# A change to a kernel

A Trainium2 kernel in Tile. Each change is traced through the code before it is run; then its result is given, and at the end why.

## The inputs

From the reference program:

~~~python
D_MODEL = 1024
BATCH = 1
SEQ = 128
DEPTH = 2
DEC_BATCH = 1
DEC_SEQ = 512
PAST_LEN = 128
GRID_W = 64
N_AH_LAYERS = (DEPTH + 1) // 2
N_ML_LAYERS = DEPTH // 2
A_HEADS = 4
A_KV_HEADS = 2
A_GROUP = A_HEADS // A_KV_HEADS
A_HEAD_DIM = 128
A_Q = A_HEADS * A_HEAD_DIM
A_KV = A_KV_HEADS * A_HEAD_DIM
Q_BLOCK = 128
ROPE_THETA = 10000.0
HY_CH = D_MODEL // 2
HY_BANDS = 8
HY_EMB = 1 + 2 * HY_BANDS
HY_W = 64
HY_TARGET = 1e-2
HY_FAST_PCT = 0.3
HY_SLOW_PCT = 1.5
HY_MAX_DECAY = math.log(HY_TARGET) / HY_FAST_PCT
HY_MIN_DECAY = math.log(HY_TARGET) / HY_SLOW_PCT
AH_IN = A_Q + 2 * A_KV + 3 * HY_CH
AH_OUT = A_Q + HY_CH
ML_HEADS = 8
ML_HEAD_DIM = D_MODEL // ML_HEADS
ML_W = ML_HEADS * ML_HEAD_DIM
ML_IN = 4 * ML_W + 4 * ML_HEADS
ML_CHUNK = 64
D_FF = 2816
NORM_EPS = 1e-6
NEG_BIG = -1e30
kernel_name = 'hybrid_diffusion_step'
~~~

The reference program's inputs, by name, type and shape:

~~~text
x_prompt: float32 [1, 128, 1024]
x_sample: float32 [1, 512, 1024]
cache_attn_k: float32 [1, 1, 128, 2, 128]
cache_attn_v: float32 [1, 1, 128, 2, 128]
state_mlstm_C: float32 [1, 1, 2, 8, 128, 128]
state_mlstm_n: float32 [1, 1, 2, 8, 128]
state_mlstm_m: float32 [1, 1, 2, 8]
c: float32 [1, 1024]
c_ctx: float32 [1024]
w_mod: float32 [2, 1024, 6144]
b_mod: float32 [2, 6144]
norm_mix_pre: float32 [2, 1024]
norm_mix_post: float32 [2, 1024]
norm_ffn_pre: float32 [2, 1024]
norm_ffn_post: float32 [2, 1024]
ffn_w_up: float32 [2, 1024, 5632]
ffn_conv_w: float32 [2, 3, 5632]
ffn_conv_b: float32 [2, 5632]
ffn_w_down: float32 [2, 2816, 1024]
ah_w_in: float32 [1, 1024, 2560]
ah_w_out: float32 [1, 1024, 1024]
attn_q_norm: float32 [1, 128]
attn_k_norm: float32 [1, 128]
hy_conv_w: float32 [1, 3, 1536]
hy_conv_b: float32 [1, 1536]
hy_w1: float32 [1, 17, 64]
hy_b1: float32 [1, 64]
hy_w2: float32 [1, 64, 64]
hy_b2: float32 [1, 64]
hy_w3: float32 [1, 64, 1024]
hy_b3: float32 [1, 1024]
hy_sin_freq: float32 [1, 2, 64]
hy_skip: float32 [1, 512]
ml_w_in: float32 [1, 1024, 4128]
ml_b_gates: float32 [1, 32]
ml_conv_w: float32 [1, 3, 2048]
ml_conv_b: float32 [1, 2048]
ml_head_norm: float32 [1, 1024]
ml_w_out: float32 [1, 1024, 1024]
~~~

## The kernel

This version passes the check below. Parts that the changes do not touch are left out, as marked.

~~~python
import math
from contextlib import ExitStack
import numpy as np
import concourse.bass as bass
import concourse.tile as tile
from concourse import mybir
from concourse._compat import with_exitstack
F32 = mybir.dt.float32
FR = mybir.dt.float32r
I32 = mybir.dt.int32
AF = mybir.ActivationFunctionType
ALU = mybir.AluOpType
AX = mybir.AxisListType
P = 128
D = 1024
KT = D // P
LS, LP = 512, 128
T = LS + LP
NTT = T // P
# ... lines 20 to 22 left out
HALVES = ((0, 1, 2), (3, 4))
# ... lines 24 to 27 left out
HC = 512
HE = 17
HW = 64
# ... lines 31 to 35 left out
for _name, _w in (
    ("g_mix0", 8), ("g_ffn0", 8), ("g_mix1", 8), ("g_ffn1", 8),
    ("fw0", 132), ("fb0", 44), ("fw1", 132), ("fb1", 44),
    ("hw", 36), ("hb", 12), ("hskip", 4),
    ("mw", 48), ("mb", 16), ("mnorm", 8), ("gb", 1), ("m0", 1),
    ("c", 16), ("hf0", 1), ("hb1", 1), ("hf1", 1), ("hb2", 1),
    ("idst", 40), ("comb", 2), ("bm0", 48), ("bm1", 48),
):
    VEC[_name] = (_n, _n + _w)
    _n += _w
NV = _n
def bc(ap, shape):
# ... lines 48 to 53 stand in the diff
        self.last = {}
        self.sides = []
        self.ready = set()
        self.cap = {"mm": 3, "aux": 2}
        self.slots = {k: [0.0] * n for k, n in self.cap.items()}
        self.fin = 0.0
        self.cold = 4500.0
        self.after = None
    @property
    def clock(self):
# ... lines 64 to 75 left out
    def avail(self, aps):
        t = 0.0
        for ap in aps:
            nm, bl = self.blocks(ap)
            w = self.wrote.get(nm)
            if w:
                t = max([t] + [w[q] for q in bl if q in w])
        return t
    def issue(self, eng, cost, outs, ins, lat=0.0):
        t = max(self.t[eng], self.avail(ins) + self.LAT)
        for o in outs + [i for i in ins if str(i.space) == bass.MemoryType.PSUM]:
            x = self.last.get(o.name)
            if x is not None and x[1] != eng:
# ... lines 89 to 101 left out
                w[q] = f
        for o in list(outs) + list(ins):
            x = self.last.get(o.name)
            if x is None or x[0] < f:
                self.last[o.name] = (f, eng)
# ... lines 107 to 116 stand in the diff
    def step(self, s):
        keep, self.fin = self.fin, 0.0
        s[2] = ()
        try:
            d = next(s[1])
        except StopIteration:
            self.sides = [x for x in self.sides if x is not s]
            self.fin = keep
            return
        s[0] = max(self.fin, s[0])
        if self.after is not None:
            s[0], self.after = max(self.clock, self.after), None
        if isinstance(d, (list, str)):
            s[2] = d
        elif d is not None:
            s[0] = self.clock + d
        self.fin = keep
    def pump(self):
        while True:
# ... lines 136 to 146 left out
        assert w is not None, [(x[1].__name__, x[2]) for x in self.sides]
        self.step(self.sides[n])
    def until(self, t):
        self.pump()
        while True:
            w, n = self.first()
            if w is None or w >= max(t, self.clock):
                return
            self.step(self.sides[n])
    def need(self, keys):
        for k in keys:
            while k not in self.ready:
                self.advance()
# ... lines 160 to 171 left out
    def gave(self, kind, ap):
        self.slots[kind].append(self.last[ap.name][0])
class Lane:
    def __init__(self, od, engine, key):
        self.od, self.engine, self.key = od, engine, key
# ... lines 177 to 190 left out
    def __getattr__(self, op):
        f = getattr(self.engine, op)
        def call(*args, **kw):
# ... lines 194 to 211 left out
            self.od.issue(self.key, self.cost(op, outs, ins), outs, ins)
            LOG.append((r.ins.name, self.key, self.od.t[self.key]))
# ... lines 214 to 217 left out
class Task:
    def __init__(self, run, src=None, prep=None, hold=False, keys=()):
        self.run, self.src, self.prep, self.hold, self.keys = run, src, prep, hold, keys
        self.w = None
class Bunch:
    def __init__(self, nc, od):
        self.tensor = nc.tensor
        self.vector, self.scalar = Lane(od, nc.vector, "DVE"), Lane(od, nc.scalar, "ACT")
        self.gpsimd, self.sync = Lane(od, nc.gpsimd, "POOL"), Lane(od, nc.sync, "SP")
@with_exitstack
def hybrid_step(ctx: ExitStack, tc: tile.TileContext, A: dict, O: dict):
    od = Order()
    nc = Bunch(tc.nc, od)
# ... lines 231 to 239 stand in the diff
    def const(shape, name, src=None, dt=F32):
        t = cst.tile(shape, dt, tag=name, name=name)
        if src is not None:
            nc.sync.dma_start(t, src)
        return t
    def page(name, dt=F32):
        return pp.tile([P, 648], dt, tag="pg", name=name)
    def row(name, dt=F32):
        return rp.tile([P, D], dt, tag="row", name=name)
    def small(name, n, dt=F32):
        return sp.tile([P, 8], dt, tag="sm", name=name)[:, :n]
    def mm(name):
        t = mmp.tile([P, 1024], F32, tag="mm", name=name)
        od.got("mm", t)
        return t
    def aux(name):
        t = auxp.tile([P, 512], F32, tag="aux", name=name)
        od.got("aux", t)
        return t
    def MM(out, lhsT, rhs, start=True, stop=True):
        r = nc.tensor.matmul(out, lhsT, rhs, start=start, stop=stop)
        n = 1
        for d in rhs.shape[1:]:
            n *= d
        t = max(107.0, n / 2.4 + 2.5)
        t = t if rhs.dtype == FR else max(214.0, 4 * n / 2.4 + 5.0)
        od.issue("PE", t, [out], [lhsT, rhs], 100.0)
        LOG.append((r.ins.name, "PE", od.t["PE"]))
    def TR(out, in_, idn=None):
        r = nc.tensor.transpose(out, in_, ident if idn is None else idn)
        od.issue("PE", 107.0, [out], [in_], 100.0)
        LOG.append((r.ins.name, "PE", od.t["PE"]))
# ... lines 272 to 275 left out
    def V(name, i=0, n=1, p0=0, p1=P):
        o = VEC[name][0]
        return vec[p0:p1, o + i : o + i + n]
    def split(h, l, src):
        nc.scalar.copy(h, src)
        nc.vector.tensor_tensor(l, src, h.bitcast(F32), op=ALU.subtract)
    def rsqrt(ss, n, scale, name, eps=EPS):
        v, y, a = small(name + "v", n), small(name + "y", n), small(name + "a", n)
        nc.vector.tensor_scalar(v, ss, scale, eps, op0=ALU.mult, op1=ALU.add)
        nc.vector.tensor_scalar(a.bitcast(I32), v.bitcast(I32), 1, None, op0=ALU.logical_shift_right)
        nc.vector.tensor_scalar(y.bitcast(I32), a.bitcast(I32), -1, RSQ, op0=ALU.mult, op1=ALU.add)
        for _ in range(3):
# ... lines 288 to 291 left out
    SPLIT3 = ((0, 0), (1, 0), (0, 1))
    def mm3(out, lhs, rhs, first=True, last=True):
# ... lines 294 to 305 left out
    def fm_task(src, act, name, evac, needs=()):
        def run(w):
            od.need(needs)
            od.take("mm")
            ps = mm(name)
            yield from fm_part(ps, w, act, 0)
            yield from fm_part(ps, w, act, 1)
            evac(ps[:, P : P + T])
            od.gave("mm", ps)
        return Task(run, src)
    def fm_head(specs, act, needs_a, needs_b):
        st = [None] * len(specs)
        def early(n):
            def run(w):
                od.need(needs_a)
                od.take("mm")
                st[n] = (mm(specs[n][1]), w)
                yield from fm_part(st[n][0], w, act, 0)
            return Task(run, specs[n][0], hold=True)
        def late(n):
            def run(_):
                od.need(needs_b)
                ps, w = st[n]
                yield from fm_part(ps, w, act, 1)
                specs[n][2](ps[:, P : P + T])
                od.gave("mm", ps)
                release()
            return Task(run)
# ... lines 334 to 358 stand in the diff
        w = lambda t: V(wname, t * nm + m)
        nc.scalar.activation(z[:, 0:T], ps, AF.Identity, bias=V(bname, m), scale=w(1))
        for a, b in ((0, LS), (LS, T)):
            nc.vector.scalar_tensor_tensor(
# ... lines 363 to 366 left out
    cs = const([P, KT, 4], "cs", dt=FR)
    sc = const([P, 16], "sc")
    nc.scalar.activation(sc, V("c", 0, 16), AF.Tanh, scale=0.5)
    nc.vector.scalar_tensor_tensor(sc, sc, 1.0, V("c", 0, 16), op0=ALU.add, op1=ALU.mult)
    nc.vector.tensor_scalar(sc, sc, 0.5, None, op0=ALU.mult)
    split(cs[:, :, 0:4:2], cs[:, :, 1:4:2], sc.rearrange("p (k s) -> p k s", s=2))
    mods = {}
    def mod_shift(l, s, pt, bias):
        m = const([P, KT, 2], f"mod_{l}{s}")
# ... lines 376 to 378 left out
        src = m if bias else pt3
# ... lines 380 to 385 left out
        mods[l, s] = m
        od.ready.add(("mod", l, s))
    def mod_early(l, s):
        st = {}
        def finish():
            r = st["r"]
            yield
            yield "aux"
            pt = aux(f"modt{l}{s}")
            for k in range(KT):
                MM(pt[:, 2 * k : 2 * k + 2], r[0:5, k * P : (k + 1) * P], V("comb", 0, 2, 0, 5))
            mod_shift(l, s, pt, False)
        def make(n, k):
            def run(w):
                if k == 0:
                    od.take("aux")
                    st["acc"] = aux(f"mod{l}{s}{n}")
                acc = st["acc"]
                od.until(od.avail(w))
                for j in range(2):
                    for q in range(2):
                        MM(acc[0:4, :], cs[:, 2 * k + j, :], w[q][:, j * 512 : j * 512 + 512],
                           k == 0 and j == 0 and q == 0, k == 3 and j == 1 and q == 1)
                if k == 3:
                    if n == 0:
                        st["r"] = row(f"modr{l}{s}")
                        nc.sync.dma_start(st["r"][4:5, :], A["b_mod"][l : l + 1, s * D : (s + 1) * D])
                    nc.scalar.copy(st["r"][0:4, n * 512 : n * 512 + 512], acc[0:4, :])
                    od.gave("aux", acc)
                    if n == 1:
                        od.spawn(finish())
                yield
# ... lines 418 to 425 stand in the diff
                yield "aux"
                pt = aux(f"modt{l}{s}")
                for k in range(KT):
                    for g in range(2):
                        MM(pt[:, 2 * k + g : 2 * k + g + 1], acc[g][:, k * P : (k + 1) * P], ones[:, 0:1])
                mod_shift(l, s, pt, True)
                return
            gain = row(f"modn{l}{s}")
            src = A["post_mix" if s == 2 else "post_ffn"][l : l + 1, :]
            nc.sync.dma_start(gain, src.broadcast_to([P, D]))
            for g in range(2):
                t = row(f"gate{l}{s}{g}")
                nc.sync.dma_start(t[0:1, :], A["b_mod"][l : l + 1, s * D : (s + 1) * D])
                for n in range(2):
                    c = slice(n * 512, n * 512 + 512)
                    yield "aux"
                    pb = aux(f"modb{l}{s}{g}{n}")
                    MM(pb, ones, acc[g][:, c], True, False)
                    MM(pb, ones[0:1, :], t[0:1, c], False, True)
                    nc.vector.tensor_tensor(t[:, c], pb, gain[:, c], op=ALU.mult)
# ... lines 446 to 480 stand in the diff
            else:
                nc.scalar.mul(xn[i], xs[i], r[:, j : j + 1])
        yield [("mod", l, s), ("mod", l, s + 1)]
        sh, gs = mods[l, s], mods[l, s + 1]
        for i in tiles:
            g = 0 if i < 4 else 1
            tk = slice(i * P, (i + 1) * P)
            od.side_after(xn[i])
            for b in range(2):
                yield "aux"
                ps = aux(f"{name}t{i}{b}")
                for q in range(4):
                    k = 4 * b + q
                    TR(ps[:, q * P : (q + 1) * P], xn[i][:, k * P : (k + 1) * P])
                y = page(f"{name}y{i}{b}")
                for q in range(4):
                    k = 4 * b + q
                    t = slice(q * P, (q + 1) * P)
                    nc.vector.tensor_scalar(y[:, t], ps[:, t], gs[:, k, g : g + 1], sh[:, k, g : g + 1],
                                            op0=ALU.mult, op1=ALU.add)
                od.gave("aux", ps)
                for q in range(4):
                    k = 4 * b + q
                    split(act[k][0][:, tk], act[k][1][:, tk], y[:, q * P : (q + 1) * P])
                yield 0
            od.ready.add((key, l, i))
    def boundary(pss, tiles, l, s, xs, nxt, name, key):
# ... lines 508 to 534 stand in the diff
    C3 = pi2 - C1 - C2
    PIB = float(np.nextafter(np.float32(np.pi), np.float32(0)))
    def sin_arg(ps, fname, bname, name):
        x = page(name + "x")[:HW, :T]
        k = page(name + "k")[:HW, :T]
        nc.vector.tensor_scalar(x, ps, V(bname, 0, 1, 0, HW), V(fname, 0, 1, 0, HW), op0=ALU.add, op1=ALU.mult)
# ... lines 541 to 546 left out
    def block(b):
        if b == 4:
            return slice(LS, T)
        t0 = (b // 2) + 2 * P * (b % 2)
        return slice(t0, t0 + 2 * P - 1, 2)
    hy = {}
# ... lines 553 to 573 stand in the diff
        src, wt = z[:HE], w[:HE, 0:HW]
        for n, (fn, bn) in enumerate((("hf0", "hb1"), ("hf1", "hb2"))):
            yield "mm"
            ps = mm(f"hyp{n}")
            MM(ps[:HW, 0:512], wt, src[:, 0:512])
            MM(ps[:HW, 512:T], wt, src[:, 512:T])
            x = sin_arg(ps[:HW, 0:T], fn, bn, f"hys{n}")
            od.gave("mm", ps)
            h = page(f"hyh{n}")
            nc.scalar.activation(h[:HW, :T], x, AF.Sin)
            src, wt = h[:HW], w[:HW, HW : 2 * HW]
# ... lines 585 to 587 left out
        c = slice(0, HC)
# ... lines 589 to 609 left out
        for ft in range(2):
            gc, gs = row(f"gc{ft}"), row(f"gs{ft}")
            yield from forward(ft, hs, hd, c, gc, gs, f"g{ft}")
            G.append((gc, gs))
        gp = row("gp")
        yield "mm"
        ps = mm("gpp")
        for q, s_ in enumerate((hs[4], hd[4])):
            MM(ps[:, q * 512 : q * 512 + 512], hy["dfp"][:, q * P : (q + 1) * P], s_[:, c])
        nc.scalar.copy(gp, ps)
        od.gave("mm", ps)
        hy["G"], hy["gp"] = G, gp
        od.ready.add("G")
    vx, vt, yv, mix = {}, {}, {}, {}
    def gated_value(i, z1, zv):
        vx[i] = page(f"vx{i}")
        nc.vector.tensor_tensor(vx[i][:, 0:T], z1[:, 0:T], zv[:, 0:T], op=ALU.mult)
        if not vt:
# ... lines 628 to 640 stand in the diff
        for q in range(2):
            nc.sync.dma_start(hy["dfi"][q], A["idft_s"][q])
        hy["dip"] = page("dip")
        nc.sync.dma_start(hy["dip"][:, 0:256], A["idft_p"])
# ... lines 645 to 677 stand in the diff
            nc.gpsimd.tensor_tensor(tq, vp[:, 512:1024], gp[:, v : v + 512], op=ALU.mult)
            nc.vector.tensor_tensor(yp[n], yp[n], tq, op=op)
        yield
        pend = None
        for hf in range(2):
            cols = slice(hf * 256, hf * 256 + 256)
            ab = [page(f"ab{hf}{q}")[:, 0:512] for q in range(4)]
            for ft in range(2):
                C, S = page(f"vc{ft}{hf}")[:, 0:512], page(f"vs{ft}{hf}")[:, 0:512]
                yield from forward(ft, vt, vt, cols, C, S, f"v{ft}{hf}")
# ... lines 688 to 696 left out
                a, b = slice(0, 256), slice(256, 512)
                o = slice(ft * 256, ft * 256 + 256)
                nc.vector.tensor_tensor(ab[0][:, o], m1[:, a], m1[:, b], op=ALU.add)
                nc.vector.tensor_tensor(ab[2][:, o], m1[:, a], m1[:, b], op=ALU.subtract)
                nc.vector.tensor_tensor(ab[1][:, o], C[:, a], C[:, b], op=ALU.subtract)
                nc.vector.tensor_tensor(ab[3][:, o], C[:, a], C[:, b], op=ALU.add)
                yield
            if hf == 0:
# ... lines 705 to 712 stand in the diff
        nc.gpsimd.tensor_tensor(vx[i][:, 0:T], z[:, 0:T], vx[i][:, 0:T], op=ALU.mult)
        mix[4 + i] = vx[i]
        od.ready.add(("mix", 4 + i))
    at = {}
    def attn_setup():
        at["rope"] = page("rope")[:, 0:512].rearrange("p (i a b) -> p i a b", i=4, a=2)
        nc.sync.dma_start(at["rope"], A["rope"])
        at["qkg"] = row("qkg")[:, 0:768].rearrange("p (a b) -> p a b", a=6)
        nc.sync.dma_start(at["qkg"], A["qk_gain"])
        at["T"] = [page(f"qkT{h}") for h in range(NH + 2)]
        at["kc"] = const([P, 2 * P], "kc", A["cache_kT"])
        at["vv"] = [page(f"vv{i}") for i in range(3)]
        at["v"] = [at["vv"][i // 2][:, (i % 2) * 256 : (i % 2) * 256 + 256] for i in range(6)]
        nc.sync.dma_start(at["v"][5], A["cache_v"])
# ... lines 727 to 732 stand in the diff
        ss = small(f"qss{i}", 6)
        nc.vector.tensor_reduce(ss, n3, axis=AX.X, op=ALU.add)
        r = rsqrt(ss, 6, 1.0 / DH, f"qn{i}")
        nc.vector.tensor_tensor(n3, six(ps[:, 0:768]), bc(r.unsqueeze(2), [P, 6, P]), op=ALU.mult)
        if i == 4:
            nc.sync.dma_start(O["new_v"], at["v"][i])
        od.gave("mm", ps)
        yield
        nc.vector.tensor_tensor(n3, n3, at["qkg"], op=ALU.mult)
        if i == 4:
            nc.sync.dma_start(O["new_k"], sq[:, 512:768])
        else:
            t = six(page(f"qrt{i}")[:, 0:384])
            u = six(page(f"qru{i}")[:, 0:384])
            c = bc(at["rope"][:, i, 0, :].unsqueeze(1), [P, 6, 64])
            s = bc(at["rope"][:, i, 1, :].unsqueeze(1), [P, 6, 64])
# ... lines 749 to 769 left out
    def scores(kv, i, a):
        h, nm = 2 * kv + a, f"{2 * kv + a}{i}"
        tk = slice(i * P, (i + 1) * P)
        nk = 5 if i < 4 else 1
        ps = mm(f"s{nm}")
# ... lines 775 to 788 left out
    def attend():
        units = [(kv, i, a) for kv in range(2) for i in range(NTT) for a in range(2)]
        pth, seen = {}, {}
        def transposed(u, p):
            kv, i, a = u
            nk = 5 if i < 4 else 1
            pt = mm(f"pt{kv}{i}{a}")
            for b in range(nk):
                TR(pt[:, b * P : (b + 1) * P], p[:, b * P : (b + 1) * P])
            pth[u] = page(f"pt{kv}{i}{a}")
            nc.scalar.copy(pth[u][:, 0 : nk * P], pt[:, 0 : nk * P])
            od.gave("mm", pt)
        def values(u):
            kv, i, a = u
            nk = 5 if i < 4 else 1
            h, tk = 2 * kv + a, slice(i * P, (i + 1) * P)
            po = aux(f"po{kv}{i}{a}")
            for b in range(nk):
                v = at["v"][(b if b < 4 else 5) if i < 4 else 4]
                MM(po[:, 0:P], v[:, kv * P : (kv + 1) * P], pth[u][:, b * P : (b + 1) * P], b == 0, b == nk - 1)
            del pth[u]
            if h not in mix:
                mix[h] = page(f"mx{h}")
            nc.scalar.copy(mix[h][:, tk], po[:, 0:P])
            od.gave("aux", po)
# ... lines 814 to 823 stand in the diff
            nc.vector.reciprocal(rr, su)
            nc.vector.tensor_scalar(p, p, rr, None, op0=ALU.mult)
            yield
            yield "mm"
            transposed(u, p)
# ... lines 829 to 836 stand in the diff
        cur = {}
        for half in halves:
            c0, c1 = half[0] * P, half[-1] * P + P
            def prep(k, c0=c0, c1=c1, name=name):
                hh, hl = page(f"{name}h{k}{c0}", FR), page(f"{name}l{k}{c0}", FR)
                split(hh[:, 0 : c1 - c0], hl[:, 0 : c1 - c0], mix[order[k]][:, c0:c1])
                cur[c0, k] = hh, hl
            r += tm_tasks(
                lambda k, i, c0=c0: [x[:, i * P - c0 : i * P - c0 + P] for x in cur[c0, k]],
                lambda k: A[wname][order[k] * P : (order[k] + 1) * P, :], KT, half, f"{name}{half[0]}",
                lambda ps, t: od.spawn(boundary(ps, t, l, 2, xs, nxt(), f"{name}p{t[0]}", "af")),
                prep=prep, needs=lambda k, n=len(half): [key(q) for q in range(KT)] if n == 3 else [key(k)])
        return r
    def act_keys(tag, l, tiles):
        return [(tag, l, i) for i in tiles]
    def up_specs(l, act, hid):
# ... lines 853 to 863 left out
                hid[j] = page(f"hid{l}{j}")
                nc.gpsimd.tensor_tensor(hid[j][:, 0:T], st.pop(j)[:, 0:T], v[:, 0:T], op=ALU.mult)
            return f
        for j in range(NJ):
# ... lines 868 to 891 stand in the diff
                hh, hl = page(f"hh{l}{k}{c0}", FR), page(f"hl{l}{k}{c0}", FR)
                split(hh[:, 0 : c1 - c0], hl[:, 0 : c1 - c0], hid[k][:, c0:c1])
                cur[c0, k] = hh, hl
            ts += tm_tasks(
                lambda k, i, c0=c0: [x[:, i * P - c0 : i * P - c0 + P] for x in cur[c0, k]],
                lambda k: A["w_down"][l, k * P : (k + 1) * P, :], NJ, half, f"dn{l}{half[0]}",
                lambda ps, t: od.spawn(boundary(ps, t, l, 5, xs, nxt and nxt(), f"f{l}p{t[0]}", "am")),
                prep=prep)
        return ts
    class Lazy:
        def __init__(self, name):
            self.name, self.t = name, None
        def __call__(self):
            if self.t is None:
# ... lines 906 to 988 left out
        ps = aux("wsp")
# ... lines 990 to 1019 left out
    def head_mix(h):
# ... lines 1021 to 1024 left out
        ps = mm(f"vT{h}")
# ... lines 1026 to 1033 left out
        ps = mm(f"kT{h}")
# ... lines 1035 to 1045 left out
        ps = mm(f"ST{h}")
# ... lines 1047 to 1054 left out
        for d in range(2):
# ... lines 1056 to 1058 left out
            lhs = bc(sel[:, g : g + 1], [104, P])
# ... lines 1060 to 1131 left out
        ss = small(f"hss{h}", 5)
# ... lines 1133 to 1142 left out
        ps = mm(f"hT{h}")
# ... lines 1144 to 1149 left out
    tasks = []
    act0 = Lazy("a0")
    tasks += mod_early(0, 0) + mod_early(0, 1)
    zz = {}
    def u_spec(m):
        def f(ps):
            z = conv(ps, "hw", "hb", m, 12, f"zh{m}")
            zz[m] = z
            if m >= 8:
                od.spawn(gated_value(m - 8, zz.pop(m - 4), zz.pop(m)))
                if m == 11:
                    od.spawn(hyena_rest())
            elif m < 4:
                od.spawn(hy_out(m, zz.pop(m)))
        return (A["w_u"][m], f"u{m}", f)
    def hyena_rest():
        yield [("vt", i) for i in range(4)]
        yield from long_conv()
    ms = [x for i in range(4) for x in (4 + i, 8 + i)]
    k0, k1 = act_keys("am", 0, HALVES[0]), act_keys("am", 0, HALVES[1])
# ... lines 1170 to 1176 stand in the diff
    def begin_attn(_):
        attn_setup()
        yield
# ... lines 1180 to 1194 stand in the diff
        yield
    tasks.append(Task(consts1))
    hsp = [x for h in range(NMH) for x in head_specs(h)]
    hsp = [(A["w_gate"], "gates", gates)] + hsp
# ... lines 1199 to 1206 stand in the diff
    def fin_n(_):
# ... lines 1208 to 1214 stand in the diff
    def issue(n):
        while state["dma"] < min(n, len(wt_tasks)):
            t = wt_tasks[state["dma"]]
            t.raw = rw.tile([P, 1024], F32, tag="raw", name=f"wr{state['dma']}")
            three = len(t.src.shape) == 3
            nc.sync.dma_start(t.raw.rearrange("p (j c) -> p j c", j=2) if three else t.raw, t.src)
            state["dma"] += 1
    def prefetch():
        n = state["cur"]
        while state["split"] < len(wt_tasks) and state["live"] < BUFS:
            q = state["split"]
            t = wt_tasks[q]
            if q <= n:
                od.need(t.keys)
# ... lines 1229 to 1244 stand in the diff
        state["live"] -= 1
        prefetch()
    state["cur"] = 0
    hy["z"], hy["w"], hy["w3"] = page("hyz"), page("hyw"), row("hyw3")
    nc.sync.dma_start(hy["z"][:HE, :T], A["hy_z"])
    nc.sync.dma_start(hy["w"][:HE, 0:HW], A["hy_w1"])
    nc.sync.dma_start(hy["w"][:HW, HW : 2 * HW], A["hy_w2"])
    nc.sync.dma_start(hy["w3"][: HW + 1, :], A["hy_w3"])
    issue(3)
    hy["dft"] = [row(f"dft{q}") for q in range(2)]
    hy["dfp"] = page("dftp")
    od.spawn(filters())
    def load_filters():
        for q in range(2):
            nc.sync.dma_start(hy["dft"][q], A["dft_s"][q])
        nc.sync.dma_start(hy["dfp"][:, 0:256], A["dft_p"])
        yield
    def prologue_x():
        junk = row("junk")
# ... lines 1264 to 1278 stand in the diff
            release()
    od.drain()
def _consts():
    f64 = np.float64
    out = {"ident": np.eye(P, dtype=np.float32)}
    def parts(n, t, f, sc=1.0):
        a = 2.0 * np.pi * (f[:, None] + 0.5) * t[None, :] / n
        return np.cos(a) * sc, np.sin(a) * sc
# ... lines 1287 to 1290 left out
    for par in range(2):
        c_, s_ = parts(1024, 2 * p + par, f)
        for comp, m in enumerate((c_, s_)):
            for q in range(2):
                s[q, :, par * 2 + comp, :] = m[:, q * P : (q + 1) * P].T
                iv[q, :, par * 2 + comp, :] = m[q * P : (q + 1) * P, :] / 512.0
# ... lines 1297 to 1319 left out
    row = np.repeat(np.arange(LS // 64), 64).astype(np.float32)
# ... lines 1321 to 1335 left out
def _layout(i):
    f = np.float32
    A = _consts()
    A["x"] = np.concatenate([i["x_sample"][0], i["x_prompt"][0]], 0)
    def tiles(w):
# ... lines 1341 to 1409 left out
def kernel(**inputs):
# ... lines 1411 to 1414 left out
    A = {k: nc.dram_tensor(f"in_{k}", a.shape, mybir.dt.from_np(a.dtype), kind="ExternalInput").ap()
# ... lines 1416 to 1430 left out
~~~

## The check

Each version is built for the chip and then run in the instruction-level simulator with its race detector on. The run must end, and the outputs must be finite and agree with the reference within bounds. A version can fail by a data race, a semaphore race, a deadlock, NaN or inf, wrong values, a read of memory that it has not written, or a refusal by the build. The simulator fills memory that was never written with NaN and refuses most reads of bytes that still belong to an earlier tile. Tile gives a tile its slot at its first write; tiles of one tag take their slots in the order in which the code first writes them, while other ready work may be reordered; a deadlock over slots is found when the kernel is built. The race detector takes semaphore waits and drains, with what follows from them, as order. Queue order serves between TensorE's matmuls and transposes, except in the row-tile case below; on another engine it does not order a compute instruction's write after an earlier compute instruction's read, whatever the distance. It also counts as data races, when nothing orders them, two engines on one PSUM bank and 32-partition quadrant, reads included; two matmuls from different row tiles of one tiling mode into one bank and quadrant; and two Pool instructions in which different Q7 cores both read or both write the same 16 partitions, the cores being counted from each operand's start partition. A wait on an engine's compute instruction covers its earlier compute instructions. Most reads of SBUF or PSUM bytes last written under another tensor's name are refused, padding included.

## Change 1, to the kernel above

~~~diff
--- before.py
+++ after.py
@@ -48,6 +48,7 @@
     return ap.broadcast_to(list(shape))
 class Order:
     LAT = 125.0
+    SLACK = 1000.0
     def __init__(self):
         self.t = dict.fromkeys(("PE", "DVE", "ACT", "POOL", "SP"), 0.0)
         self.wrote = {}
@@ -107,10 +108,12 @@
         self.fin = max(self.fin, f)
     def side_after(self, *aps):
         self.after = self.avail(aps)
-    def spawn(self, gen, after=()):
-        self.sides.append([max(self.clock, self.avail(after)), gen, ()])
+    def spawn(self, gen, after=(), low=False):
+        self.sides.append([max(self.clock, self.avail(after)), gen, (), low])
     def when(self, s):
         r = s[2]
+        if s[3] and not r:
+            return max(s[0], self.t["DVE"] - self.SLACK, self.t["ACT"] - self.SLACK)
         if isinstance(r, str):
             return max(s[0], min(self.slots[r])) if self.slots[r] else None
         return s[0] if all(k in self.ready for k in r) else None
@@ -231,9 +234,10 @@
     ctx.enter_context(tc.manual_schedule())
     cst = ctx.enter_context(tc.tile_pool(name="cst", bufs=1))
     wp = ctx.enter_context(tc.tile_pool(name="wp", bufs=3))
-    rw = ctx.enter_context(tc.tile_pool(name="rw", bufs=4))
+    rw = ctx.enter_context(tc.tile_pool(name="rw", bufs=3))
+    mw = ctx.enter_context(tc.tile_pool(name="mw", bufs=3))
     rp = ctx.enter_context(tc.tile_pool(name="rp", bufs=11))
-    pp = ctx.enter_context(tc.tile_pool(name="pp", bufs=45))
+    pp = ctx.enter_context(tc.tile_pool(name="pp", bufs=42))
     sp = ctx.enter_context(tc.tile_pool(name="sp", bufs=24))
     mmp = ctx.enter_context(tc.tile_pool(name="mmp", bufs=3, space=bass.MemoryType.PSUM))
     auxp = ctx.enter_context(tc.tile_pool(name="auxp", bufs=2, space=bass.MemoryType.PSUM))
@@ -334,25 +338,37 @@
         return [early(n) for n in range(len(specs))] + [late(n) for n in range(len(specs))]
     def tm_tasks(lhs, src, nk, tiles, name, finish, prep=None, needs=lambda k: (), single=False):
         pss = {}
+        held = {}
+        def step(k, i, w):
+            a = lhs(k, i)
+            od.until(od.avail(list(w) + list(a)))
+            for q, (x, y) in enumerate(SPLIT3):
+                for n in range(2):
+                    s = slice(n * 512, n * 512 + 512)
+                    MM(pss[i][:, s], a[x], w[y][:, s], k == 0 and q == 0, k == nk - 1 and q == 2)
         def make(k):
             def run(w):
                 od.need(needs(k))
+                held[k] = w
+                if k == nk - 2:
+                    yield
+                    return
                 for i in tiles:
                     if k == 0:
                         od.take("mm")
                         pss[i] = mm(f"{name}_{i}")
-                    a = lhs(k, i)
-                    od.until(od.avail(list(w) + list(a)))
-                    for q, (x, y) in enumerate(SPLIT3):
-                        for n in range(2):
-                            s = slice(n * 512, n * 512 + 512)
-                            MM(pss[i][:, s], a[x], w[y][:, s], k == 0 and q == 0, k == nk - 1 and q == 2)
+                    if k == nk - 1:
+                        step(k - 1, i, held[k - 1])
+                        yield
+                    step(k, i, w)
                     if k == nk - 1 and single:
                         finish(pss[i], i)
                     yield
-                if k == nk - 1 and not single:
-                    finish(dict(pss), tiles)
-            return Task(run, src(k), prep=None if prep is None else (lambda: prep(k)), keys=needs(k))
+                if k == nk - 1:
+                    release()
+                    if not single:
+                        finish(dict(pss), tiles)
+            return Task(run, src(k), prep=None if prep is None else (lambda: prep(k)), keys=needs(k), hold=k == nk - 2)
         return [make(k) for k in range(nk)]
     def conv(ps, wname, bname, m, nm, name):
         z = page(name)
@@ -418,8 +434,7 @@
             src = A["w_mod"][l, k * 256 : (k + 1) * 256, s * D + n * 512 : s * D + n * 512 + 512]
             return Task(run, src.rearrange("(j p) c -> p j c", p=P))
         return [make(n, k) for n in range(2) for k in range(4)]
-    def mod_tasks(l, s, keys=()):
-        acc = []
+    def mod_section(l, s):
         def finish():
             yield
             if s not in (2, 5):
@@ -446,35 +461,46 @@
                     od.gave("aux", pb)
                 mods[l, s, g] = t
             od.ready.add(("mod", l, s))
-        def make(k):
-            def go(w):
-                if k == 0:
-                    od.need(keys)
-                    acc.extend(row(f"acc{l}{s}{g}") for g in range(2))
-                    nc.vector.tensor_scalar(acc[0], w, sc[:, 0:1], None, op0=ALU.mult)
-                    nc.scalar.mul(acc[1], w, sc[:, 1:2])
-                else:
-                    c = sc[:, 2 * k : 2 * k + 2]
-                    nc.vector.scalar_tensor_tensor(acc[0], w, c[:, 0:1], acc[0], op0=ALU.mult, op1=ALU.add)
-                    nc.scalar.mul(w, w, c[:, 1:2])
-                    nc.gpsimd.tensor_tensor(acc[1], acc[1], w, op=ALU.add)
-                if k == KT - 1:
-                    od.spawn(finish(), acc)
-            return Task(None, A["w_mod"][l, k * P : (k + 1) * P, s * D : (s + 1) * D], prep=go, keys=keys)
-        return [make(k) for k in range(KT)]
+        def load(k):
+            w = mw.tile([P, D], F32, tag="mw", name=f"mw{l}{s}{k}")
+            nc.sync.dma_start(w, A["w_mod"][l, k * P : (k + 1) * P, s * D : (s + 1) * D])
+            return w
+        w = [load(0), load(1)]
+        acc = [row(f"acc{l}{s}{g}") for g in range(2)]
+        for k in range(KT):
+            if k + 2 < KT:
+                w.append(load(k + 2))
+            od.side_after(w[k])
+            yield
+            c = sc[:, 2 * k : 2 * k + 2]
+            if k == 0:
+                nc.vector.tensor_scalar(acc[0], w[k], c[:, 0:1], None, op0=ALU.mult)
+                nc.scalar.mul(acc[1], w[k], c[:, 1:2])
+            else:
+                nc.vector.scalar_tensor_tensor(acc[0], w[k], c[:, 0:1], acc[0], op0=ALU.mult, op1=ALU.add)
+                nc.scalar.mul(w[k], w[k], c[:, 1:2])
+                nc.gpsimd.tensor_tensor(acc[1], acc[1], w[k], op=ALU.add)
+        od.spawn(finish(), acc)
+    def mod_chain(sections, keys):
+        yield list(keys)
+        for l, s in sections:
+            yield from mod_section(l, s)
+    def spawn_mods(*sections, keys=()):
+        def run(_):
+            od.spawn(mod_chain(sections, keys), low=True)
+            yield
+        return Task(run)
     def new_act(name):
         return [(page(f"{name}h{k}", FR), page(f"{name}l{k}", FR)) for k in range(KT)]
-    def pre_norm(xs, tiles, l, s, act, name, key, junk=None):
+    def pre_norm(xs, tiles, l, s, act, name, key, xn):
         n = len(tiles)
         ss = small(name + "ss", n)
-        xn = {}
         for j, i in enumerate(tiles):
-            xn[i] = row(f"{name}n{i}") if junk is None else junk
             nc.scalar.activation(xn[i], xs[i], AF.Square, accum_out=ss[:, j : j + 1])
-            if junk is not None:
-                xn[i] = xs[i]
         yield
         r = rsqrt(ss, n, 1.0 / D, name)
+        if l == 0 and s == 0:
+            xn = xs
         for j, i in enumerate(tiles):
             if j % 2:
                 nc.vector.tensor_scalar(xn[i], xs[i], r[:, j : j + 1], None, op0=ALU.mult)
@@ -508,27 +534,27 @@
         n = len(tiles)
         ss = small(name + "ss", n)
         t = {}
+        if nxt is not None and tiles[0]:
+            yield [(key, l + (s == 5), i) for i in range(tiles[0])]
+        BF = mybir.dt.bfloat16
+        junk = page(name + "j").bitcast(BF)[:, 0:D]
         for j, i in enumerate(tiles):
             t[i] = row(f"{name}t{i}")
-            nc.scalar.activation(t[i], pss[i], AF.Square, accum_out=ss[:, j : j + 1])
-            if xs[i] is None:
-                xs[i] = row(f"x{i}")
-                nc.sync.dma_start(xs[i], A["x"][i * P : (i + 1) * P, :])
+            nc.scalar.copy(t[i], pss[i])
+            od.gave("mm", pss[i])
+            nc.scalar.activation(junk, t[i], AF.Square, accum_out=ss[:, j : j + 1])
         yield
         r = rsqrt(ss, n, 1.0 / D, name)
         yield [("mod", l, s)]
         for j, i in enumerate(tiles):
-            nc.vector.scalar_tensor_tensor(t[i], pss[i], r[:, j : j + 1], mods[l, s, 0 if i < 4 else 1],
+            nc.vector.scalar_tensor_tensor(t[i], t[i], r[:, j : j + 1], mods[l, s, 0 if i < 4 else 1],
                                            op0=ALU.mult, op1=ALU.mult)
-            od.gave("mm", pss[i])
-        for i in tiles:
             nc.vector.tensor_tensor(xs[i], xs[i], t[i], op=ALU.add)
             if nxt is None:
                 nc.sync.dma_start(O["y"][i * P : (i + 1) * P, :], xs[i])
         if nxt is None:
             return
-        yield
-        yield from pre_norm(xs, tiles, l + (s == 5), 3 if s == 2 else 0, nxt, name + "n", key)
+        yield from pre_norm(xs, tiles, l + (s == 5), 3 if s == 2 else 0, nxt, name + "n", key, t)
     pi2 = 2.0 * math.pi
     C1 = 6.28125
     C2 = float(np.float32(np.float32(pi2 - C1) // 2.0**-22 * 2.0**-22))
@@ -553,21 +579,23 @@
     def forward(ft, src_c, src_s, cols, C, S, name):
         n = cols.stop - cols.start
         for comp, src, dst in ((0, src_c, C), (1, src_s, S)):
-            yield "mm"
-            ps = mm(f"{name}f{comp}")
+            one = n <= 256
+            yield "aux" if one else "mm"
+            ps = (aux if one else mm)(f"{name}f{comp}")
+            w = 256 if one else 512
             for par in range(2):
                 for q in range(2):
                     o = (par * 2 + comp) * 256 + ft * P
-                    MM(ps[:, par * 512 : par * 512 + n], hy["dft"][q][:, o : o + P],
+                    MM(ps[:, par * w : par * w + n], hy["dft"][q][:, o : o + P],
                        src[par * 2 + q][:, cols], q == 0, q == 1)
             t = page(f"{name}o{comp}")[:, 0:n]
-            nc.scalar.copy(t, ps[:, 512 : 512 + n])
+            nc.scalar.copy(t, ps[:, w : w + n])
             nc.vector.tensor_tensor(dst[:, 0:n], ps[:, 0:n], t, op=ALU.add)
             if comp == 0:
                 nc.vector.tensor_tensor(dst[:, n : 2 * n], ps[:, 0:n], t, op=ALU.subtract)
             else:
                 nc.vector.scalar_tensor_tensor(dst[:, n : 2 * n], ps[:, 0:n], -1.0, t, op0=ALU.mult, op1=ALU.add)
-            od.gave("mm", ps)
+            od.gave("aux" if one else "mm", ps)
             yield
     def filters():
         z, w, w3 = hy["z"], hy["w"], hy["w3"]
@@ -628,13 +656,14 @@
             for b in range(5):
                 vt[b] = page(f"vt{b}")
         yield
-        yield "mm"
-        ps = mm(f"vxt{i}")
-        for b in range(5):
-            TR(ps[:, b * P : (b + 1) * P], vx[i][:, block(b)])
-        for b in range(5):
-            nc.scalar.copy(vt[b][:, i * P : (i + 1) * P], ps[:, b * P : (b + 1) * P])
-        od.gave("mm", ps)
+        for bs in ((0, 1, 2, 3), (4,)):
+            yield "aux"
+            ps = aux(f"vxt{i}")
+            for b in bs:
+                TR(ps[:, b % 4 * P : b % 4 * P + P], vx[i][:, block(b)])
+            for b in bs:
+                nc.scalar.copy(vt[b][:, i * P : (i + 1) * P], ps[:, b % 4 * P : b % 4 * P + P])
+            od.gave("aux", ps)
         od.ready.add(("vt", i))
     def load_idft():
         hy["dfi"] = [row(f"dfi{q}") for q in range(2)]
@@ -645,33 +674,37 @@
     def inverse(i, ab, yp):
         ch = slice(i * P, (i + 1) * P)
         cl = (i % 2) * P
-        ps = mm(f"iy{i}")
+        ps = aux(f"iy{i}")
         for par in range(2):
             for n, (ft, comp) in enumerate(((0, 0), (0, 1), (1, 0), (1, 1))):
                 o = (par * 2 + comp) * 256
                 MM(ps[:, par * 256 : par * 256 + 256],
                    ab[par * 2 + comp][:, ft * 256 + cl : ft * 256 + cl + P],
                    hy["dfi"][ft][:, o : o + 256], n == 0, n == 3)
+        ys = vx[i][:, 0:LS].rearrange("p (t a) -> p t a", a=2)
+        nc.vector.scalar_tensor_tensor(ys, ys, V("hskip", i), ps.rearrange("p (a t) -> p t a", a=2),
+                                       op0=ALU.mult, op1=ALU.add)
+        od.gave("aux", ps)
+        yield "aux"
+        ps = aux(f"iz{i}")
         for q in range(2):
-            MM(ps[:, 512:T], yp[q][:, ch], hy["dip"][:, q * P : (q + 1) * P], q == 0, q == 1)
-        ys = vx[i][:, 0:LS].rearrange("p (t a) -> p t a", a=2)
-        nc.vector.scalar_tensor_tensor(ys, ys, V("hskip", i), ps[:, 0:LS].rearrange("p (a t) -> p t a", a=2),
+            MM(ps[:, 0:P], yp[q][:, ch], hy["dip"][:, q * P : (q + 1) * P], q == 0, q == 1)
+        nc.vector.scalar_tensor_tensor(vx[i][:, LS:T], vx[i][:, LS:T], V("hskip", i), ps[:, 0:P],
                                        op0=ALU.mult, op1=ALU.add)
-        nc.vector.scalar_tensor_tensor(vx[i][:, LS:T], vx[i][:, LS:T], V("hskip", i), ps[:, LS:T],
-                                       op0=ALU.mult, op1=ALU.add)
-        od.gave("mm", ps)
+        od.gave("aux", ps)
         od.ready.add(("y", i))
     def long_conv():
         yield ["G"]
         G, gp = hy["G"], hy["gp"]
-        yield "mm"
-        ps = mm("vpp")
+        vp = row("vpc")
         for q in range(2):
-            MM(ps[:, q * 512 : q * 512 + 512], hy["dfp"][:, q * P : (q + 1) * P], vt[4][:, 0:HC])
-        vp = row("vpc")
-        nc.scalar.copy(vp, ps)
-        od.gave("mm", ps)
-        yp = (page("ypr")[:, 0:512], page("ypi")[:, 0:512])
+            yield "aux"
+            ps = aux("vpp")
+            MM(ps, hy["dfp"][:, q * P : (q + 1) * P], vt[4][:, 0:HC])
+            nc.scalar.copy(vp[:, q * 512 : q * 512 + 512], ps)
+            od.gave("aux", ps)
+        ypr = row("yp")
+        yp = (ypr[:, 0:512], ypr[:, 512:1024])
         for n, (u, v, op) in enumerate(((0, 512, ALU.subtract), (512, 0, ALU.add))):
             tq = page(f"vpt{n}")[:, 0:512]
             nc.vector.tensor_tensor(yp[n], vp[:, 0:512], gp[:, u : u + 512], op=ALU.mult)
@@ -705,8 +738,8 @@
                 load_idft()
             yield
             for i in (2 * hf, 2 * hf + 1):
-                yield "mm"
-                inverse(i, ab, yp)
+                yield "aux"
+                yield from inverse(i, ab, yp)
                 yield
     def hy_out(i, z):
         yield [("y", i)]
@@ -727,6 +760,8 @@
     def qkv_evac(ps, i):
         nc.scalar.copy(at["v"][i], ps[:, 768:1024])
         six = lambda x: x.rearrange("p (a b) -> p a b", a=6)
+        if i > 1:
+            yield [("qk", i - 2)]
         sq = row(f"qsq{i}")
         n3 = six(sq[:, 0:768])
         nc.scalar.activation(sq[:, 0:768], ps[:, 0:768], AF.Square)
@@ -814,10 +849,10 @@
             seen[h] = seen.get(h, 0) + 1
             if seen[h] == NTT:
                 od.ready.add(("mix", h))
-        def unit(u):
+        def unit(n, u):
             kv, i, a = u
             nk = 5 if i < 4 else 1
-            yield [("qk", j) for j in (range(NTT - 1) if i < 4 else (4,))]
+            yield [("qk", j) for j in range(NTT)] + [("at", j) for j in range(n - 3)]
             yield "mm"
             p, su, rr = scores(*u)
             yield
@@ -829,8 +864,9 @@
             yield
             yield "aux"
             values(u)
-        for u in units:
-            od.spawn(unit(u))
+            od.ready.add(("at", n))
+        for n, u in enumerate(units):
+            od.spawn(unit(n, u))
     def out_proj(mix, wname, order, l, nxt, xs, halves, name):
         r = []
         key = lambda k: ("mix", l, order[k]) if l else ("mix", order[k])
@@ -868,24 +904,13 @@
             specs.append((A["w_up"][l, j], f"g{l}{j}", gate(j)))
             specs.append((A["w_up"][l, NJ + j], f"u{l}{j}", value(j)))
         return specs
-    def weave(tasks, extra, start):
-        out = list(tasks[:start])
-        rest = tasks[start:]
-        n = 0
-        for q, t in enumerate(rest):
-            out.append(t)
-            while n < len(extra) and n * len(rest) < (q + 1) * len(extra):
-                out.append(extra[n])
-                n += 1
-        return out + extra[n:]
     NPRE = 3
-    def ffn(l, act, nxt, xs, extra):
+    def ffn(l, act, nxt, xs):
         hid, cur = {}, {}
         specs = up_specs(l, act, hid)
         ka, kb = act_keys("af", l, HALVES[0]), act_keys("af", l, HALVES[1])
         ts = fm_head(specs[:NPRE], act, ka, kb)
         ts += [fm_task(s, act, n, f) for s, n, f in specs[NPRE:]]
-        ts = weave(ts, extra, 2 * NPRE)
         for half in HALVES:
             c0, c1 = half[0] * P, half[-1] * P + P
             def prep(k, c0=c0, c1=c1):
@@ -1170,7 +1195,7 @@
     tasks += fm_head([u_spec(m) for m in ms[:NPRE]], act0, k0, k1)
     tasks += [fm_task(*u_spec(m)[:1], act0, *u_spec(m)[1:]) for m in ms[NPRE:]]
     qs = []
-    for half in ((0, 1), (2, 3), (4,)):
+    for half in HALVES:
         qs.append(tm_tasks(lambda k, i: [x[:, i * P : (i + 1) * P] for x in act0[k]],
                            lambda k: A["w_in0"][k * P : (k + 1) * P, 0:D], KT, half, f"qkv{half[0]}",
                            lambda ps, i: od.spawn(qkv_evac(ps, i)), single=True))
@@ -1180,15 +1205,21 @@
     def spawn_attn(_):
         attend()
         yield
-    md = mod_tasks(0, 3) + mod_tasks(0, 4) + mod_tasks(0, 2, [("y", i) for i in range(4)])
     x0 = [fm_task(*u_spec(m)[:1], act0, *u_spec(m)[1:]) for m in range(4)]
-    tasks += [Task(begin_attn)] + qs[0] + qs[1] + qs[2] + [Task(spawn_attn)] + weave(x0, md, 0)
+    tasks += x0 + [Task(begin_attn), spawn_mods((0, 3), (0, 4), (0, 2), keys=[("y", i) for i in range(4)])]
+    tasks += qs[0] + qs[1] + [Task(spawn_attn)]
     xs = [None] * NTT
+    def load_x(_):
+        for i in range(NTT):
+            xs[i] = row(f"x{i}")
+            nc.sync.dma_start(xs[i], A["x"][i * P : (i + 1) * P, :])
+        yield
+    tasks.append(Task(load_x))
     act1 = Lazy("a1")
     tasks += out_proj(mix, "w_out0", [4, 5, 6, 7, 0, 1, 2, 3], 0, act1, xs, HALVES, "o0")
     act2 = Lazy("a2")
-    md = [t for l, s in ((0, 5), (1, 0), (1, 1)) for t in mod_tasks(l, s)]
-    tasks += ffn(0, act1, act2, xs, md)
+    tasks.append(spawn_mods((0, 5), (1, 0), (1, 1)))
+    tasks += ffn(0, act1, act2, xs)
     def consts1(_):
         ml["msk"] = const([P, 2, P], "msk", A["tmask"])
         ml["n"] = const([P, 16], "ntile")
@@ -1199,8 +1230,7 @@
     ka, kb = act_keys("am", 1, HALVES[0]), act_keys("am", 1, HALVES[1])
     ts = fm_head(hsp[:NPRE], act2, ka, kb)
     ts += [fm_task(s, act2, n, f) for s, n, f in hsp[NPRE:]]
-    md = [t for s in (3, 4, 2) for t in mod_tasks(1, s)]
-    ts = weave(ts, md, 8)
+    ts.insert(8, spawn_mods((1, 3), (1, 4), (1, 2)))
     tasks += ts
     act3 = Lazy("a3")
     tasks += out_proj(mix1, "w_out1", list(range(8)), 1, act3, xs, ((0, 1), (2,), (3, 4)), "o1")
@@ -1208,7 +1238,8 @@
         nc.sync.dma_start(O["new_n"], ml["n"])
         yield
     tasks.append(Task(fin_n))
-    tasks += ffn(1, act3, None, xs, mod_tasks(1, 5))
+    tasks.append(spawn_mods((1, 5)))
+    tasks += ffn(1, act3, None, xs)
     wt_tasks = [t for t in tasks if t.src is not None]
     state = {"dma": 0, "split": 0, "live": 0}
     AHEAD, BUFS = 2, 3
@@ -1229,16 +1260,13 @@
             elif not all(k in od.ready for k in t.keys):
                 return
             issue(q + 1)
-            if t.run is None:
-                t.prep(t.raw)
-            else:
-                h = wp.tile([P, 1024], FR, tag="wh", name=f"wh{q}")
-                l = wp.tile([P, 1024], FR, tag="wl", name=f"wl{q}")
-                split(h, l, t.raw)
-                t.w = (h, l)
-                if t.prep is not None:
-                    t.prep()
-                state["live"] += 1
+            h = wp.tile([P, 1024], FR, tag="wh", name=f"wh{q}")
+            l = wp.tile([P, 1024], FR, tag="wl", name=f"wl{q}")
+            split(h, l, t.raw)
+            t.w = (h, l)
+            if t.prep is not None:
+                t.prep()
+            state["live"] += 1
             state["split"] += 1
             issue(state["split"] + 3)
     def release():
@@ -1264,15 +1292,13 @@
         x = [row(f"xa{i}") for i in range(NTT)]
         for i in range(NTT):
             nc.sync.dma_start(x[i], A["x"][i * P : (i + 1) * P, :])
-        od.spawn(pre_norm(x, list(range(NTT)), 0, 0, act0(), "pn0", "am", junk), x)
+        od.spawn(pre_norm(x, list(range(NTT)), 0, 0, act0(), "pn0", "am", [junk] * NTT), x)
     od.spawn(load_filters())
     prologue_x()
     for t in tasks:
         if t.src is not None:
             state["cur"] = wt_tasks.index(t)
         prefetch()
-        if t.run is None:
-            continue
         for _ in t.run(t.w):
             od.pump()
         if t.src is not None and not t.hold:
~~~

### Trace

1. Hunks, in order.
- `Order`: `SLACK`, a `low` flag in `spawn` and `when`; emission order only.
- Pools: `rw` 4→3, new `mw` 3, `pp` 45→42.
- `tm_tasks`: steps nk-2 and nk-1 run together per tile; `hold` on nk-2, one extra `release()`.
- `mod_section`, `mod_chain`, `spawn_mods` replace `mod_tasks`; tags `mw`, `row`.
- `pre_norm`: `xn` passed in; `xn = xs` for (0,0).
- `boundary`: PSUM copied to `t[i]`, bf16 `junk` page, new key wait, `x` load removed.
- `forward`, `gated_value`, `inverse`, `long_conv`: `mm` → `aux`; `yp` moves from two pages to one row.
- `qkv_evac`: yield on `("qk", i-2)`; `unit`: keys `("qk", all)`, `("at", j<n-3)`.
- `weave` removed; qkv halves become `HALVES`; `x0` moves before qkv; `load_x` task; `prefetch` loses the `run is None` arm.

2. Does SBUF grow? `rw` and `mw` go from 4 to 6 tiles of 4096 B: +8192 B per partition. `pp` loses 3 × 648 × 4 = 7776 B. Net +416 B. Sum: `wp` 2 tags × 3 × 4096 = 24576; `rw` 12288; `mw` 12288; `rp` 11 × 4096 = 45056; `pp` 42 × 2592 = 108864; `sp` 24 × 32 = 768. Total 203840 B, against about 212992 B usable by the Trainium skill, "SBUF — State Buffer". That leaves 9152 B for `cst`. Visible constants: `vec` 623 columns = 2492 B, `kc` 1024, `msk` 1024, `ident` and `ones` 512 each, `cs`, `sc`, eight `mod_` tiles and `ntile` about 770: near 6300 B. The lines holding the other constants are left out. On the printed ones it fits.

3. `tm_tasks`, KT = 8, tiles (0,1,2). k=0 takes three `mm` and starts each bank with `k == 0 and q == 0`. k=6 stores `held[6]` and returns, with `hold` keeping `live`. k=7 runs `step(6,i)` then `step(7,i)`, stop only at k=7, q=2. `release()` inside frees 6, the main loop frees 7. While 6 is held, `live` ≤ 3 still admits 7 and one more, matching `wp` bufs 3. `cur[c0,6]` stays in the dict. In `out_proj`, `needs(7)` is met after `needs(6)`. The sums are unchanged.

4. `mod_section`. Loads 0 and 1 come first; trip k=0 loads 2 (three slots full); trip k=1 loads 3, whose slot comes from `w[0]`, read on trip 0 by instructions already emitted. Trip k=5 loads 7; k=6, 7 load nothing. The next section's `load(0)`, `load(1)` follow after all reads of the previous eight. `nc.scalar.mul(w[k], w[k], ...)` overwrites after the VectorE read: a cross-engine write-after-read on one tile, tracked by Tile. `acc` is now local before `finish()` runs, so the closure finds it. GpSimd operands are SBUF, full 128 partitions.

5. `boundary`. `page` is 648 fp32 = 1296 bf16, so `[:, 0:D]` fits. `junk` is only written, by ScalarE, three times in a row: same-tile writes that Tile tracks. `accum_out` comes from the fp32 results, by the Trainium skill, "ScalarE activation tables: per-element evaluation and per-set limits", so `ss` keeps its precision. The copy `t[i] ← pss[i]` precedes `od.gave`, and the later multiply reads `t[i]`. `ss` is allocated before the new yield but first written after it, which only matters for slot order. The new key for half (3,4) is `(key, l+(s==5), 0..2)`; `pre_norm` adds `(key, l, i)` with that same layer, so it is met. In `pre_norm`, `Square` overwrites `t[i]` after the VectorE add read it; cross-engine, tracked. `xs[i]` is written by `load_x` before `out_proj`, and the prologue scales its own `xa` copy in place as before.

6. `forward` with n=256. par 0 writes `ps[:, 0:256]`, par 1 `ps[:, 256:512]`, one bank. Could the second start spoil the first? The Trainium skill, "PSUM — Partial Sum Buffer", says a start clears bits, not data, and matmuls complete in program order. Group 0 has finished both q before group 1 starts. `inverse` already used that pattern with four matmuls per group, again sequential. ScalarE reads `ps[:, 256:512]` and VectorE `ps[:, 0:256]` in the same bank now: both VectorE reads take `t`, the ScalarE output, so they follow it. One PSUM input each.

7. `gated_value`: b=0..3 fill columns 0..511, then b=4 uses 0..127 of a fresh tile; every column read was written. `inverse`: each `aux()` follows a `yield "aux"` and is given back before the next yield; `iz` writes and reads `0:P`. `long_conv`: `vp` halves are written at q=0, 1 before use. `yp` halves are written by VectorE before `inverse` reads them. No side holds `aux` across a yield.

8. `mm` slots in qkv half (0,1,2). All three are taken. At k=7 `qkv_evac(2)` holds its tile until `("qk",0)`. Evac 0 gives its `mm` back before its `yield`, so a slot is free for whatever it takes next; the lines after that are left out. Half (3,4) takes slots through `od.take`, which advances sides. Evac 3 needs qk 1, evac 4 needs qk 2; the chain has no cycle on the printed lines. Units n=0..3 need no `at`; n=19 needs 0..15. Unit order is monotone.

9. `row` count, 11 slots. During `long_conv`: `dft` 2, `G` 4, `gp`, `vpc`, `yp`, `dfi` 2 gives 11 at most; `gp` and `vpc` die once `yp` is formed, before `load_idft`, so 9 there. The mods chain waits for the four `y` keys, when those rows are dead. Then `qkg` 1, `qsq` at most 2 through the new key, `acc` 2 to 4. After `load_x`: `xs` 5, `acc` 2, `gain` 1, gates 2 = 10, plus `qkg` or a late `qsq` while evac 3, 4 finish, or the first `t[i]`. At `boundary` (0,1,2): `xs` 5, `t` 3, gates 2 = 10, plus `gain` or `acc` if section (0,2) is late. `t[i]` is written before `yield [("mod", l, s)]`; were all three `t` live with 5 + 2 + 1 + 2, the count would be 13. That needs the low-priority chain still running after eight weight steps and all of attention, since half (0,1,2) needs all eight `mix` keys. The chain starts before qkv, so it has a long lead. In `ffn` and layer 1 the chains start ahead of dozens of tasks likewise; between FFN halves `xs` 5, gates 2, `t` 3 is 10, and the new key keeps `t3`, `t4` from joining them. With `nxt is None` the key is skipped, but `xs[0..2]` and `t[0..2]` die at the store.

10. `page` count, 42. FFN down: `hid` 22, `cur` up to 6, `junk` 1, the next `act` 16 = 45 if all overlapped, and a `y` page of `pre_norm` on top. The `act` pages are first written in `pre_norm` of half (0,1,2), while half (3,4) consumes `hid[k]` one per step, so the overlap shrinks with k; the depth reached at that moment depends on the cost model, whose lines are left out. In attention: `act0` 16 dies after qkv, `mix` 8, `qkT` 6, `vv` 3, `rope`, four units in flight through the `at` key. No certain overflow follows.

11. Weighing. No certain fault appears in values, PSUM banks or uninitialised reads. The riskiest new access is the shared bank in `forward`, closed by `nc.vector.tensor_tensor(dst[:, 0:n], ps[:, 0:n], t, ...)` depending on the copy. The possible fault is a slot deadlock in `pp` at 42 or `rp` at 11, bounded by the new keys but not provably excluded. A pass is the forecast, deadlock second.

Verdict before the run: it passes the check (chance of passing: 62 in 100).

### Result

The version deadlocked.

~~~text
DeadlockException: Deadlock detected!
Tile acc051_3415 (needed by I-3419, InstActivation from kernel.py::197) is waiting for a slot of tag 'row' of pool 'rp' (bufs=11); all of that tag's slots are held by acc020_3112, acc021_3113, acc050_3414, o0p0t0_3175, o0p0t1_3178, o0p0t2_3181, x0_2196, x1_2198, x2_2200, x3_2202, x4_2204.
Tile mw053_3420 (needed by I-3421, InstDMACopy from kernel.py::197) is waiting for a slot of tag 'mw' of pool 'mw' (bufs=3); all of that tag's slots are held by mw050_3410, mw051_3412, mw052_3416.
If the tiles on a line above must be live at the same time, raise bufs= for their tag or give some of them another tag.
  line 1444, in kernel: with tile.TileContext(nc) as tc:
~~~

## Trying a fix

The `row` line names `acc020`, `acc021`, `acc050`, three `o0p0t` tiles and five `x` tiles: 2+1+3+5 = 11 of `bufs=11`; `acc051` is the twelfth. `mw053` waits behind it, since `mw050` to `mw052` await those accumulators. `boundary` now copies into `t[i]` before `yield [("mod", l, s)]`. The keyless second `spawn_mods` starts (0,5) while (0,2) has yet to write gain and gates, which free `acc02` and let `t` proceed. Step 9 weighed a late (0,2), but not the second chain. Even without (0,5), 5+3+2 leaves one row for gain and none for a gate. The repair here finishes the sections before `t`, starts (0,5) and (1,5) after the previous gates' last readers, and runs sections singly, because `finish()` is spawned beside the next `acc` pair. More `bufs` would spend scarce SBUF.

~~~diff
--- before.py
+++ after.py
@@ -486,4 +486,5 @@
         for l, s in sections:
             yield from mod_section(l, s)
+            yield [("mod", l, s)]
     def spawn_mods(*sections, keys=()):
         def run(_):
@@ -535,6 +536,10 @@
         ss = small(name + "ss", n)
         t = {}
-        if nxt is not None and tiles[0]:
-            yield [(key, l + (s == 5), i) for i in range(tiles[0])]
+        keys = [("mod", l, s)]
+        if nxt is not None:
+            ln, sn = l + (s == 5), 3 if s == 2 else 0
+            keys += [("mod", ln, sn), ("mod", ln, sn + 1)]
+            keys += [(key, ln, i) for i in range(tiles[0])]
+        yield keys
         BF = mybir.dt.bfloat16
         junk = page(name + "j").bitcast(BF)[:, 0:D]
@@ -546,5 +551,4 @@
         yield
         r = rsqrt(ss, n, 1.0 / D, name)
-        yield [("mod", l, s)]
         for j, i in enumerate(tiles):
             nc.vector.scalar_tensor_tensor(t[i], t[i], r[:, j : j + 1], mods[l, s, 0 if i < 4 else 1],
@@ -1219,5 +1223,5 @@
     tasks += out_proj(mix, "w_out0", [4, 5, 6, 7, 0, 1, 2, 3], 0, act1, xs, HALVES, "o0")
     act2 = Lazy("a2")
-    tasks.append(spawn_mods((0, 5), (1, 0), (1, 1)))
+    tasks.append(spawn_mods((0, 5), (1, 0), (1, 1), keys=act_keys("af", 0, range(NTT))))
     tasks += ffn(0, act1, act2, xs)
     def consts1(_):
@@ -1239,5 +1243,5 @@
         yield
     tasks.append(Task(fin_n))
-    tasks.append(spawn_mods((1, 5)))
+    tasks.append(spawn_mods((1, 5), keys=act_keys("af", 1, range(NTT))))
     tasks += ffn(1, act3, None, xs)
     wt_tasks = [t for t in tasks if t.src is not None]
~~~

At a boundary the rows are now 5 `x`, 2 gates and 3 `t`, 10 of 11; in a gate section 5 `x`, 2 `acc`, gain and 2 gates are also 10, before any row of left-out layer 1 code. The waiting boundary holds `mm` slots, but the modulation chain needs only `aux`, so no cycle arises. The remaining risks are `page` at 42 during FFN down, where `hid`, `cur` and the next activations overlap, and rows in left-out layer 1 code. Chance of passing: 72 in 100.

The patched version passed the check.

The run confirms that no slot deadlock remains, in `pp` neither. The patched version was not run on a chip. The patch cures the fault. It gives up freeing `mm` before the modulations are ready, and the accumulation of a section beside the previous `finish()`. That serial order and the wait for the next norm's two sections were not tested alone, so their need is not proven.

## Why change 1 failed

By the check's description, a tag's tiles take their slots in the order in which the code first writes them, so `acc051`, which waits for a slot, cannot be overtaken by the later-written gain and gate rows of (0,2), whose use would free `acc020` and `acc021` and let the `t` rows go. In the earlier kernel, `weave` placed the tasks of (0,2) in the task line before `out_proj`, and those of (0,5) after the `fm_head` tasks, which need the `af` keys.

On a chip. The build stops while the instructions are being ordered, so no program exists and nothing reaches a chip.

The trace in hindsight. Step 9 reached the count of 13 and dismissed it: "The chain starts before qkv, so it has a long lead." An early spawn does not ensure early progress. The printed `when` holds a `low` side until `self.t["DVE"] - self.SLACK` and the ACT equivalent, so the chain can fall behind while those engines run ahead; how far depends on cost lines that are left out. The chain also waits for four `y` keys, and (0,2) is its last section. The ids agree: `acc020_3112` comes after `x4_2204`.

"In `ffn` and layer 1 the chains start ahead of dozens of tasks likewise" missed that the keyless (0,5) chain directly follows `out_proj`, whose `boundary` is only spawned. Step 11 called the `rp` risk "bounded by the new keys", but no new key separated the `t` rows from the `acc` rows of either chain, so the forecast of a pass was wrong.

Step 2 gave `vec` 623 columns; the printed widths add up to 668, or 2672 B. No message reports a space fault. The `pp` deadlock feared in steps 10 and 11 did not appear in the patched version, which keeps `bufs=42`.

To carry over. When work moves from the ordered task list into a low-priority side chain, count the shared tag's slots with the chain at its latest, and add any chain spawned without keys. If a consumer writes tiles of that tag before yielding on the chain's key and the count exceeds `bufs`, an order that the code enforces, such as a key, closes the risk, and so do enough `bufs` or a tag of its own; an assumed head start does not.
